# A change to a kernel

A Trainium2 kernel in Tile for eight cores. Each change is traced through the code before it is run; then its result is given, and at the end why.

## The inputs

From the reference program:

~~~python
D_MODEL = 1024
BATCH = 1
SEQ = 512
DEPTH = 2
CHUNK = 64
N_MIXERS = 2
N_A = (DEPTH + 1) // 2
N_B = DEPTH // 2
FOX_HEADS = 16
FOX_HEAD_DIM = D_MODEL // FOX_HEADS
Q_BLOCK = 128
RNN_WIDTH = (4 * D_MODEL // 3) // 128 * 128
RNN_BLOCKS = 16
RNN_BLOCK_W = RNN_WIDTH // RNN_BLOCKS
CONV_WIDTH = 4
RG_C = 8.0
D_FF = (8 * D_MODEL // 3 + 255) // 256 * 256
RMS_EPS = 1e-6
kernel_name = "fox_rglru_macaron_hybrid"
_drawn_inputs = setup_float32
def setup_float32(seed: int = 0) -> dict:
    key = jax.random.key(0)
    ks = jax.random.split(key, 24)
    D, R = D_MODEL, RNN_WIDTH
    a0 = jax.random.uniform(ks[20], (N_B, R), jnp.float32, 0.9, 0.999)
    s0 = a0 ** (1.0 / RG_C)
    return {
        "x": jax.random.normal(ks[0], (BATCH, SEQ, D), jnp.float32),
        "ffn1_norm": _gain(ks[1], (DEPTH, D)),
        "ffn1_w_gu": _normal(ks[2], (DEPTH, D, 2 * D_FF), D),
        "ffn1_w_down": _normal(ks[3], (DEPTH, D_FF, D), D_FF),
        "mix_norm": _gain(ks[4], (DEPTH, D)),
        "ffn2_norm": _gain(ks[5], (DEPTH, D)),
        "ffn2_w_gu": _normal(ks[6], (DEPTH, D, 2 * D_FF), D),
        "ffn2_w_down": _normal(ks[7], (DEPTH, D_FF, D), D_FF),
        "fox_w_in": _normal(ks[8], (N_A, D, 3 * D + FOX_HEADS), D),
        "fox_b_f": 2.0 + 0.5 * jax.random.normal(ks[9], (N_A, FOX_HEADS), jnp.float32),
        "fox_w_out": _normal(ks[10], (N_A, D, D), D),
        "lru_w_in": _normal(ks[11], (N_B, D, 2 * R), D),
        "lru_conv_w": _normal(ks[12], (N_B, CONV_WIDTH, R), CONV_WIDTH),
        "lru_conv_b": 0.02 * jax.random.normal(ks[13], (N_B, R), jnp.float32),
        "lru_w_a": _normal(ks[14], (N_B, RNN_BLOCKS, RNN_BLOCK_W, RNN_BLOCK_W), RNN_BLOCK_W),
        "lru_b_a": 0.02 * jax.random.normal(ks[15], (N_B, R), jnp.float32),
        "lru_w_i": _normal(ks[16], (N_B, RNN_BLOCKS, RNN_BLOCK_W, RNN_BLOCK_W), RNN_BLOCK_W),
        "lru_b_i": 0.02 * jax.random.normal(ks[17], (N_B, R), jnp.float32),
        "lru_lambda": jnp.log(s0) - jnp.log1p(-s0),
        "lru_w_out": _normal(ks[18], (N_B, R, D), R),
        "final_norm": _gain(ks[19], (D,)),
    }
def setup_float32(seed=0):
    import zlib
    import numpy as np
    out = dict(_drawn_inputs(seed))
    spreads = {}
    factors = {'lru_b_a': 34.257, 'lru_b_i': 21.804}
    for name, (base, spread) in spreads.items():
        noise = np.random.default_rng([zlib.crc32(name.encode()), seed]).standard_normal(out[name].shape)
        drawn = base * np.exp(spread * noise) if base else spread * noise
        out[name] = __import__('jax').numpy.asarray(drawn.astype(out[name].dtype))
    for name, factor in factors.items():
        out[name] = (out[name] * factor).astype(out[name].dtype)
    return out
def setup_inputs():
    return {k: jnp.asarray(v).astype(jnp.bfloat16) for k, v in setup_float32(0).items()}
~~~

## The kernel

This version passes the check below. Parts that the changes do not touch are left out, as marked.

~~~python
import random
import concourse.bass as bass
from concourse import mybir
from contextlib import ExitStack
BF = mybir.dt.bfloat16
F32 = mybir.dt.float32
ALU = mybir.AluOpType
ACT = mybir.ActivationFunctionType
AX = mybir.AxisListType
RG = [list(range(8))]
SH = ("core_a", "core_b", "hbm")
D = 1024
DT = 8
T = 512
NH = 4
H = T // NH
NB = H // 128
TC = H // 8
FE = DT * TC
F = 352
DFF = 2816
FT = [(0, 128), (128, 128), (256, 96)]
RW = 1280
CW = 160
BW = 80
EAGER = 13.0
SPREAD = 2.5
GU = 3
DN = 2
MS = 2
NEG = -1.0e30
EPS = 1e-6
DELTA = 0.05
STAG = 2
BOOST = 16
SEED = 42362
AMP = 0.0
NOISE = 0.5
FILL = 0.8
GAPT = 0.06
OFFS = ()
PSUM_SUM = ()
def input_shard_spec():
    return {
        "ffn1_w_down": (None, SH, None),
        "ffn2_w_down": (None, SH, None),
        "fox_b_f": (None, SH),
        "fox_w_out": (None, SH, None),
        "lru_conv_w": (None, None, SH),
        "lru_conv_b": (None, SH),
        "lru_w_a": (None, SH, None, None),
        "lru_b_a": (None, SH),
        "lru_w_i": (None, SH, None, None),
# ... lines 54 to 57 left out
class Ten:
    def __init__(self, pool, space, shape, dt, name, tag, bufs, prev=None):
        self.prev = prev
        self.pool, self.space, self.shape, self.dt = pool, space, list(shape), dt
        self.name, self.tag, self.bufs = name, tag or name, bufs
        self.real = None
        self.acc = []
        self.left = 0
        self.last = 0.0
        self.placed = False
    def get(self):
        if self.real is None:
            self.real = self.pool.tile(self.shape, self.dt, name=self.name, tag=self.tag, bufs=self.bufs)
        return self.real
    def __getitem__(self, idx):
# ... lines 73 to 75 left out
        for d, n in enumerate(self.shape):
            i = idx[d] if d < len(idx) else slice(None)
            if isinstance(i, int):
                reg.append((i, i + 1))
# ... lines 80 to 84 left out
class View:
    def __init__(self, ten, reg, chain, ext):
        self.ten, self.reg, self.chain, self.ext = ten, reg, chain, ext
    def _with(self, name, a, k, ext):
        return View(self.ten, self.reg, self.chain + [(name, a, k)], ext)
    def rearrange(self, *a, **k):
        n = 1
        for e in self.ext[1:]:
            n *= e
        return self._with("rearrange", a, k, [self.ext[0], n])
    def unsqueeze(self, d):
        return self._with("unsqueeze", (d,), {}, self.ext)
    def broadcast_to(self, shape):
        return self._with("broadcast_to", (shape,), {}, list(shape))
    def __getitem__(self, idx):
        ext = []
        for d, n in enumerate(self.ext):
            a, b, _ = (idx[d] if d < len(idx) else slice(None)).indices(n)
            ext.append(b - a)
        return self._with("__getitem__", (idx,), {}, ext)
    def get(self):
        v = self.ten.get()
        for name, a, k in self.chain:
            v = getattr(v, name)(*a, **k)
        return v
    @property
    def fe(self):
        n = 1
        for e in self.ext[1:]:
            n *= e
        return n
def real(v):
    return v.get() if isinstance(v, View) else v
class Op:
    __slots__ = ("i", "eng", "cost", "fn", "preds", "succs", "prio", "tset", "tens", "news", "npred", "ready", "start", "h", "g", "b",
                 "end", "kind", "inst", "lat", "tag", "cols", "nfill")
class Recorder:
    def __init__(self, nc, tc):
        self.nc, self.tc = nc, tc
        self.ops = []
        self.pslots = {}
        self.h = self.g = self.b = 0
        self.filler = None
    def ten(self, pool, space, shape, dt, name, tag=None, bufs=1, fifo=False):
        key = (id(pool), tag or name)
        t = Ten(pool, space, shape, dt, name, tag, bufs, self.pslots.get(key) if fifo else None)
        self.pslots[key] = t
        return t
    def add(self, eng, cost, fn, outs, ins, kind="op", tset=None, lat=0.13, after=()):
        op = Op()
        op.i, op.eng, op.cost, op.fn, op.kind, op.tset, op.lat = len(self.ops), eng, cost, fn, kind, tset, lat
        preds = set(o.i for o in after)
        op.tens = []
        op.h, op.g, op.b = self.h, self.g, self.b
        for views, w in ((ins, False), (outs, True)):
            for v in views:
                if not isinstance(v, View):
# ... lines 142 to 145 left out
                for oi, reg, ow in t.acc:
                    if not (w or ow) or oi == op.i:
                        continue
                    if t.space == "PSUM" or all(a < d and c < b for (a, b), (c, d) in zip(reg, v.reg)):
                        preds.add(oi)
        for views, w in ((ins, False), (outs, True)):
            for v in views:
                if isinstance(v, View):
# ... lines 154 to 160 left out
    def schedule(self, delta, stag, boost, seed=0, amp=0.0, noise=0.0, offs=()):
# ... lines 162 to 164 left out
        for o in ops:
            for p in o.preds:
                ops[p].succs.append(o)
            for t in o.tens:
                t.placed, t.left, t.last = False, 0, 0.0
        for o in ops:
            for t in o.tens:
                t.left += 1
        extra = {"coll": 0.8, "coll1": 1.5, "dma": 1.8}
        for o in reversed(ops):
            o.prio = o.cost + extra.get(o.kind, 0.0) + max([s.prio + (o.lat if (o.eng != "PE" or s.eng != "PE") else 0.0) for s in o.succs],
                                  default=0.0)
        rng = random.Random(seed)
# ... lines 178 to 185 left out
        free = {}
# ... lines 187 to 197 left out
        while len(order) < n:
# ... lines 199 to 257 left out
            if o.kind == "dma":
                free[o.eng] = est + 0.06
                s = max(dma_free, est + 0.9)
                dma_free = s + o.cost
                end = s + o.cost + 0.9
                loaded += o.cost
                free[o.eng] = max(est + 0.38, s - 2.2) if loaded < EAGER else s + o.cost * (SPREAD - 1.0)
            elif o.kind in ("coll", "coll1"):
                w = 0.0 if o.kind == "coll" else 0.7
                free[o.eng] = est + 0.12 + w
                s = max(dma_free, est + 0.45 + w)
                dma_free = s + o.cost
                end = s + o.cost + 0.35
            elif o.eng == "PE":
                slow = 1.0 if cols.get(int(est / tick) - 1, 0.0) >= 3060 else 1.63
# ... lines 273 to 279 left out
                cols[w] = cols.get(w, 0.0) + o.cols
                end = est + o.cost * slow
                free[o.eng] = pe_end = end
            else:
                end = est + o.cost
                free[o.eng] = end
            o.end = end
# ... lines 287 to 297 left out
            order.append(o)
        self.order = sorted(order, key=lambda o: (o.start, o.i))
        self.span = max(o.end for o in order)
        self.load = load
    def issue(self):
        load = self.load
        if -1 in load:
            self.nc.scalar.preload_act_table_set(load[-1])
        for o in self.order:
            for _ in range(o.nfill):
                self.filler()
            o.inst = o.fn()
            if o.i in load:
                self.nc.scalar.preload_act_table_set(load[o.i])
            if o.kind == "dma" and o.tens and any(t.acc[0][0] == o.i or o.succs for t in o.tens):
                ref = None
                for p in self.order:
                    if p.start > o.start:
                        break
                    if p.kind == "op" and p.inst is not None and p.eng in ("PE", "DVE") and p.end <= o.start + 0.2 and (
                            ref is None or p.end > ref.end):
                        ref = p
                if ref is not None and o.start > 8.0:
                    self.tc.add_manual_dep(o.inst.ins, ref.inst.ins.name,
                                           mybir.DependencyInfo(mybir.DependencyClass.Sync, mybir.DependencyReason.DATA),
                                           reason="pace the weight loads")
SETS = {
    "Silu": ["silu_and_others"],
    "Gelu_apprx_tanh": ["gelu_apprx_tanh_and_others"],
    "Exp": ["natural_log_exp_and_others"],
    "Ln": ["natural_log_exp_and_others"],
}
class Eng:
    def __init__(self, rec, name, eng):
        self.rec, self.name, self.eng = rec, name, eng
    def __getattr__(self, op):
        def call(*a, **k):
            return self.record(op, a, k)
        return call
    def record(self, op, a, k):
# ... lines 338 to 351 left out
        if op == "activation":
# ... lines 353 to 355 left out
            if nm == "Tanh":
                tset = TANH
        cost = self.cost(op, outs[0], ins, k)
        def fn():
            return getattr(self.eng, op)(*[real(v) for v in a], **{key: real(v) for key, v in k.items()})
        op_ = self.rec.add(self.name, cost, fn, outs, ins, tset=tset, lat=0.2 if self.name == "PE" else 0.13)
        if self.name == "PE":
            op_.cols = outs[0].fe * ins[0].ext[0] / 128.0
        return op_
    def cost(self, op, out, ins, k):
        n = out.fe if out.ten.space == "SBUF" or op != "tensor_reduce" else out.fe
        allv = [out] + ins
# ... lines 368 to 372 left out
        if self.name == "ACT":
            c = 0.055 + n / 1200.0 + (0.09 if "accum_out" in k else 0.0) + (0.042 if op == "activation" else 0.0)
            if isinstance(k.get("bias"), View):
                c += 0.05
            if op == "mul" and len(ins) > 1:
                c += 0.09
            return c
# ... lines 380 to 392 left out
        if self.name == "POOL":
            if op in ("memset", "affine_select"):
                return 0.03 + n * 0.0017
            if "mhalf" in [v.ten.name for v in ins]:
                return 0.35 + 0.165 * n
            return 0.1 + n * 0.0021
        raise AssertionError(self.name)
class PEng(Eng):
    def mm(self, n, rhs):
        return max(0.027, n * 0.000525) if rhs.ten.dt == BF else 0.1
    def group(self, calls):
        outs = [c[0] for c in calls]
        ins = [v for c in calls for v in c[1:3]]
        cost = 0.0
        for c in calls:
            n = c[0].fe
            cost += self.mm(n, c[2])
        if calls[0][0].fe < 32:
            cost += 0.12 if len(calls) > 1 else 0.09
        def fn():
            r = None
            for o, l, m, st, sp in calls:
                r = self.eng.matmul(real(o), real(l), real(m), start=st, stop=sp, skip_group_check=True)
            return r
        op = self.rec.add("PE", cost, fn, outs, ins, lat=0.2)
        op.tag = len(calls)
        op.cols = sum(c[0].fe * c[1].ext[0] / 128.0 for c in calls)
        return op
TANH = ["gelu_apprx_tanh_and_others", "silu_and_others"]
class Pool:
    def __init__(self, rec, pool, space, bufs):
        self.rec, self.pool, self.space, self.bufs = rec, pool, space, bufs
    def tile(self, shape, dt, name, tag=None, bufs=None, fifo=False):
        return self.rec.ten(self.pool, self.space, shape, dt, name, tag, bufs or self.bufs, fifo)
def kernel(tc, ins, outs):
    nc = tc.nc
    rec = Recorder(nc, tc)
    V, S = Eng(rec, "DVE", nc.vector), Eng(rec, "ACT", nc.scalar)
    G, PE = Eng(rec, "POOL", nc.gpsimd), PEng(rec, "PE", nc.tensor)
# ... lines 432 to 434 left out
    with ExitStack() as es:
        cst = Pool(rec, es.enter_context(tc.sbuf_pool(name="cst", bufs=1)), "SBUF", 1)
        wp = Pool(rec, es.enter_context(tc.sbuf_pool(name="wp", bufs=1)), "SBUF", 1)
        ap = Pool(rec, es.enter_context(tc.sbuf_pool(name="ap", bufs=2)), "SBUF", 2)
        ps = Pool(rec, es.enter_context(tc.psum_pool(name="ps", bufs=2)), "PSUM", 2)
        def load(dst, src, cost):
            return rec.add("SP", cost, lambda: nc.sync.dma_start(out=real(dst), in_=src), [dst], [], kind="dma")
        idf = cst.tile([128, 128], F32, name="idf")
        G.memset(idf[:], 0.0)
        G.affine_select(out=idf[:], in_=idf[:], compare_op=ALU.not_equal, fill=1.0, base=0,
                        pattern=[[-1, 128]], channel_multiplier=1)
        idb = cst.tile([128, 128], BF, name="idb")
        V.tensor_copy(idb[:], idf[:])
        nidb = cst.tile([128, 128], BF, name="nidb")
        V.tensor_scalar(nidb[:], idf[:], -1.0, None, ALU.mult)
        tri = cst.tile([128, 128], F32, name="tri")
        G.memset(tri[:], 1.0)
        G.affine_select(out=tri[:], in_=tri[:], compare_op=ALU.is_ge, fill=0.0, base=0,
                        pattern=[[1, 128]], channel_multiplier=-1)
        mq = cst.tile([128, 128], BF, name="mq")
        G.memset(mq[:], 0.0)
        G.affine_select(out=mq[:], in_=mq[:], compare_op=ALU.is_ge, fill=NEG, base=0,
                        pattern=[[-1, 128]], channel_multiplier=1)
        mk = cst.tile([128, 128], BF, name="mk")
        G.memset(mk[:], 0.0)
        G.affine_select(out=mk[:], in_=mk[:], compare_op=ALU.is_ge, fill=NEG, base=0,
                        pattern=[[1, 128]], channel_multiplier=-1)
        onesf = cst.tile([128, 128], F32, name="onesf")
        V.memset(onesf[:], 1.0)
        onesb = cst.tile([128, 128], BF, name="onesb")
        V.memset(onesb[:], 1.0)
        inv = cst.tile([128, 1], BF, name="inv")
        V.memset(inv[:], 1.0 / D)
        mhalf = cst.tile([128, 4], F32, name="mhalf")
        V.memset(mhalf[:], -0.5)
        warm = cst.tile([128, 128], BF, name="warm")
        wps = ps.tile([128, 128], F32, name="wps", tag="wps", bufs=1)
        def filler():
            nc.tensor.matmul(real(wps[:]), real(warm[:]), real(warm[:]), start=True, stop=True, skip_group_check=True)
        rec.filler = filler
        xr = cst.tile([128, 4, D], BF, name="xr")
        gains = cst.tile([128, 7, DT], BF, name="gains")
        graw0 = cst.tile([2, D], BF, name="graw0")
        graw = cst.tile([5, D], BF, name="graw")
        xo = cst.tile([64, D], BF, name="xo")
        wgu, wdn = {}, {}
        def load_x(t):
            load(xr[:, t, :], x_in[0, t * 128:(t + 1) * 128, :], 0.78)
        def load_gu(i, wg_d, l):
            g = wp.tile([128, DT, 2, F], BF, name=f"wgu{i}", tag="wgu", bufs=3)
            wgu[i] = g
            for kk in range(0, DT, 2):
                for u in range(2):
                    load(g[:, kk:kk + 2, u, :],
                         wg_d[l, kk * 128:(kk + 2) * 128, bass.ds(pid * F + u * DFF, F)].rearrange(
                             "(k p) f -> p k f", p=128), 0.546)
        def load_dn(i, wd_d, l):
            d = wp.tile([128, 3, D], BF, name=f"wdn{i}", tag="wdn", bufs=3)
            wdn[i] = d
            for j, (f0, fn) in enumerate(FT):
                load(d[:fn, j, :], wd_d[l, f0:f0 + fn, :], 0.78)
# ... lines 496 to 501 left out
        load_dn(0, ins["ffn1_w_down"], 0)
        for h in range(NH):
            load(xo[h * TC:(h + 1) * TC, :], x_in[0, bass.ds(pid * TC + h * H, TC), :], 0.2)
        load(graw[0:2, :], ins["mix_norm"][:, :], 0.012)
        load(graw[2:4, :], ins["ffn2_norm"][:, :], 0.012)
        load(graw[4:5, :], ins["final_norm"][:].rearrange("(o d) -> o d", o=1), 0.012)
        wfq = wp.tile([128, DT, 2, 128], BF, name="wfq")
        wfv = wp.tile([128, DT, 130], BF, name="wfv")
# ... lines 510 to 518 left out
        wfo = wp.tile([128, D], BF, name="wfo")
        load(wfo[:], ins["fox_w_out"][0], 0.78)
        bfb = cst.tile([128, 2], BF, name="bfb")
        load(bfb[:], ins["fox_b_f"][0:1, :].broadcast_to([128, 2]), 0.06)
        load_gu(1, ins["ffn2_w_gu"], 0)
        load_dn(1, ins["ffn2_w_down"], 0)
        load_gu(2, ins["ffn1_w_gu"], 1)
        load_dn(2, ins["ffn1_w_down"], 1)
        wli = wp.tile([128, DT, 2, CW], BF, name="wli")
# ... lines 528 to 532 left out
        wla = wp.tile([BW + 1, 2, 2, BW], BF, name="wla")
        cw = cst.tile([BW + 1, 2, 4, BW + 1], BF, name="cw")
        G.memset(cw[:].rearrange("p a b c -> p (a b c)"), 0.0)
        for b in range(2):
            G.tensor_copy(cw[64:BW + 1, b, 3, BW:BW + 1], idb[64:BW + 1, BW:BW + 1])
        for u, nm in enumerate(("a", "i")):
            load(wla[0:BW, :, u, :], ins["lru_w_" + nm][0].rearrange("b c d -> c b d"), 0.142)
            load(wla[BW:BW + 1, :, u, :], ins["lru_b_" + nm][0:1, :].rearrange("o (b c) -> o b c", b=2), 0.01)
        load(cw[BW:BW + 1, :, 3, 0:BW], ins["lru_conv_b"][0:1, :].rearrange("o (b c) -> o b c", b=2), 0.01)
        wlo = wp.tile([BW, 2, D], BF, name="wlo")
        load(wlo[:], ins["lru_w_out"][0].rearrange("(b c) d -> c b d", b=2), 0.965)
        lraw = cst.tile([8, CW], BF, name="lraw")
# ... lines 545 to 549 left out
        def bank(tag, shape, dt=F32):
            return ps.tile(shape, dt, name=tag, tag=tag, bufs={"gu": GU, "dn": DN, "ms": MS}[tag])
        for src, i0, n in ((graw0, 0, 2), (graw, 2, 5)):
            gps = bank("ms", [128, DT, 8], BF)
            for k in range(DT):
                PE.transpose(gps[:, k, 0:n], src[:, k * 128:(k + 1) * 128], idb[0:n, 0:n])
            V.tensor_copy(gains[:, i0:i0 + n, :], gps[:, :, 0:n].rearrange("p k i -> p i k"))
        GI = [0, 2, 4, 1, 3, 5, 6]
        xres = []
        def make_res():
            rp = bank("ms", [128, DT, 64], BF)
            for k in range(DT):
                PE.transpose(rp[:, k, :], xo[:, k * 128:(k + 1) * 128], idb[0:64, 0:64])
            for h in range(NH):
                xt = ap.tile([128, TC, DT], F32, name=f"xres{h}", bufs=2)
                V.tensor_copy(xt[:], rp[:, :, h * TC:(h + 1) * TC].rearrange("p k c -> p c k"))
                xres.append(xt)
        def first_norm(h):
            hh = ap.tile([128, DT, H], BF, name=f"h0_{h}", bufs=1)
            for t2 in range(NB):
                t = h * NB + t2
                ss = ap.tile([128, 1], F32, name="ss")
                sqj = ap.tile([128, D], BF, name="sqj", bufs=1)
                S.activation(sqj[:], xr[:, t, :], ACT.Square, accum_out=ss[:])
                vs = ap.tile([128, 1], F32, name="vs")
                V.tensor_scalar(vs[:], ss[:], 1.0 / D, EPS, ALU.mult, ALU.add)
                rs = ap.tile([128, 1], F32, name="rs0")
                G.tensor_tensor(rs[:], vs[:], mhalf[:, 0:1], ALU.pow)
                xs = ap.tile([128, D], BF, name="xs")
                V.tensor_scalar(xs[:], xr[:, t, :], rs[:], None, ALU.mult)
                tp = bank("dn", [128, DT, 128], BF)
                for k in range(DT):
                    PE.transpose(tp[:, k, :], xs[:, k * 128:(k + 1) * 128], idb[:])
                V.tensor_tensor(hh[:, 0:4, t2 * 128:(t2 + 1) * 128], tp[:, 0:4, :],
                                gains[:, 0, 0:4].unsqueeze(2).broadcast_to([128, 4, 128]), ALU.mult)
                for k in range(4, DT):
                    S.mul(hh[:, k, t2 * 128:(t2 + 1) * 128], tp[:, k, :], gf[:, k:k + 1])
            return lambda k: hh[:, k, :]
        gf = cst.tile([128, DT], F32, name="gf")
        V.tensor_copy(gf[:], gains[:, 0, :])
        last = [[] for _ in range(NH)]
        def send(h, box, i, dst, src, cost, first=None, **kw):
            def fn():
                if first is not None:
                    with tc.collective(replica_groups=RG, shared_outs=[real(o) for o in first], sems=len(first),
                                       stream=h + 1) as cc:
                        box["cc"] = cc
                        inc = cc.remote_dma_broadcast_einops(real(dst), real(src), remote_sem=cc.sems[i], **kw)
                else:
                    cc = box["cc"]
                    inc = cc.remote_dma_broadcast_einops(real(dst), real(src), remote_sem=cc.sems[i], **kw)
                cc.wait_inc(cc.sems[i], inc, acquire=[real(dst)])
            after = [box["op"]] if first is None else list(last[h])
            op = rec.add("POOL", cost, fn, [dst] + (list(first) if first else []), [src], after=after,
                         kind="coll1" if first else "coll")
            if first:
                last[h] = []
                box["op"] = op
            last[h].append(op)
        def exchange(h, part, scale, i):
            gi = GI[i + 1]
            recv = ap.tile([128, 8, FE], BF, name=f"recv{h}", bufs=1)
            hg = ap.tile([128, 8, TC, DT], BF, name=f"hg{h}", bufs=1)
            box = {}
            send(h, box, 0, recv[:], part[:].rearrange("p s c k -> p s (c k)"), max(2.91 / NH, 1.456),
                 first=[recv[:], hg[:]], rearrange="R p S f -> S p R f")
            xn = ap.tile([128, TC, DT], F32, name=f"xres{h}", bufs=2)
            xnf = xn[:].rearrange("p c k -> p (c k)")
            if i in PSUM_SUM:
                sm = bank("ms", [128, FE])
                PE.group([(sm[:], idb[:], recv[:, r, :], r == 0, r == 7) for r in range(8)])
                V.scalar_tensor_tensor(xnf, sm[:], scale, xres[h][:].rearrange("p c k -> p (c k)"), ALU.mult, ALU.add)
            else:
                a4 = ap.tile([128, 4, FE], BF, name="a4")
                V.tensor_tensor(a4[:], recv[:, 0:4, :], recv[:, 4:8, :], ALU.add)
                a2 = ap.tile([128, 2, FE], BF, name="a2")
                V.tensor_tensor(a2[:], a4[:, 0:2, :], a4[:, 2:4, :], ALU.add)
                x1 = ap.tile([128, FE], F32, name="x1")
                V.scalar_tensor_tensor(x1[:], a2[:, 0, :], scale, xres[h][:].rearrange("p c k -> p (c k)"), ALU.mult, ALU.add)
                V.scalar_tensor_tensor(xnf, a2[:, 1, :], scale, x1[:], ALU.mult, ALU.add)
            xres[h] = xn
            sq = ap.tile([128, TC, DT], BF, name="sq")
            G.tensor_tensor(sq[:], xn[:], xn[:], ALU.mult)
            xg = ap.tile([128, TC, DT], F32, name="xg")
            V.tensor_tensor(xg[:], xn[:], gains[:, gi, :].unsqueeze(1).broadcast_to([128, TC, DT]), ALU.mult)
            mp = bank("ms", [TC, 1])
            PE.group([(mp[:], sq[:, :, k], inv[:], k == 0, k == DT - 1) for k in range(DT)])
            vs = ap.tile([TC, 1], F32, name="vsx", bufs=4)
            V.tensor_scalar(vs[:], mp[:], EPS, None, ALU.add)
            rs = ap.tile([TC, 1], BF, name="rsx", bufs=4)
            G.tensor_tensor(rs[:], vs[:], mhalf[0:TC, 0:1], ALU.pow)
            bp = bank("ms", [128, TC])
            PE.group([(bp[:], rs[:].broadcast_to([TC, 128]), idb[0:TC, 0:TC], True, True)])
            hn = ap.tile([128, TC, DT], BF, name=f"hn{h}", bufs=1)
            V.tensor_tensor(hn[:], xg[:], bp[:].unsqueeze(2).broadcast_to([128, TC, DT]), ALU.mult)
            send(h, box, 1, hg[:].rearrange("p r c k -> p r (c k)"), hn[:].rearrange("p c k -> p (c k)"),
                 max(2.91 / NH, 1.456), repeat="R p f -> S p R f")
            n = 8 // NB
            tok = lambda k, t2: hg[:, t2 * n:(t2 + 1) * n, :, k].rearrange("p r c -> p (r c)")
            rhs = lambda k: hg[:, :, :, k].rearrange("p r c -> p (r c)")
            rhs.tok = tok
            return rhs
        def down(h, lhs, rhs, kt):
            part = ap.tile([128, 8, TC, DT], BF, name=f"part{h}", bufs=1)
            U = 512 // H
            nb = DT // U
            banks = [bank("dn", [128, U, H]) for _ in range(nb)]
            for j in range(kt):
                for b in range(nb):
                    PE.group([(banks[b][:, u, :], lhs(j, b * U + u), rhs(j), j == 0 and u == 0, j == kt - 1)
                              for u in range(U)])
            for b in range(nb):
                dst = part[:, :, :, U * b:U * b + U]
                src = banks[b][:].rearrange("p u (s c) -> p s c u", s=8)
                if b % 2 == 0:
                    S.copy(dst, src)
                else:
                    V.tensor_copy(dst, src)
            return part
        def ffn(h, i, hb):
            g, d = wgu[i], wdn[i]
            rhs = hb
            act = ap.tile([128, 3, H], BF, name=f"act{h}", bufs=1)
            banks = [bank("gu", [128, 2, 256]) for _ in FT]
            def mm(j, u, k):
                f0, fn = FT[j]
                return (banks[j][:fn, u, 0:H], g[:, k, u, f0:f0 + fn], rhs(k), k == 0 and u == 0, k == DT - 1)
            if i == 0 and h == 0:
                for k in range(DT):
                    PE.group([mm(j, u, k) for j in range(3) for u in range(2)])
            else:
                for j in range(3):
                    for u in range(2):
                        PE.group([mm(j, u, k) for k in range(4)])
                        PE.group([mm(j, u, k) for k in range(4, 8)])
            for j, (f0, fn) in enumerate(FT):
                b = banks[j]
                sg = ap.tile([128, H], BF, name="sg", bufs=3)
                S.activation(sg[:fn], b[:fn, 0, 0:H], ACT.Silu)
                V.tensor_tensor(act[:fn, j, :], b[:fn, 1, 0:H], sg[:fn], ALU.mult)
            return down(h, lambda j, m: d[:FT[j][1], j, m * 128:(m + 1) * 128], lambda j: act[:FT[j][1], j, :], 3)
        qh = [cst.tile([66, T], BF, name=f"qh{e}") for e in range(2)]
        kh = [cst.tile([66, T], BF, name=f"kh{e}") for e in range(2)]
        nfa = cst.tile([128, 4, 2], F32, name="nfa")
        va = cst.tile([128, 4, 2, 128], BF, name="va")
        G.memset(va[:].rearrange("p a b c -> p (a b c)"), 1.0)
        for e in range(2):
            G.memset(qh[e][64:66, :], 1.0)
        ls = cst.tile([128, 4, 2], F32, name="ls")
        lsum = cst.tile([128, 4, 2], F32, name="lsum")
        V.memset(lsum[:, 0, :], 0.0)
        def fox(h, hb):
            rhs, lhs_t = hb, hb.tok
            c0 = h * H
            T0 = h * NB
            qk = bank("gu", [128, 2, 256])
            for u in range(2):
                PE.group([(qk[:, u, 0:H], wfq[:, k, u, :], rhs(k), k == 0 and u == 0, k == DT - 1) for k in range(DT)])
            for e in range(2):
                p0 = e * 64
                S.mul(qh[e][0:64, c0:c0 + H], qk[p0:p0 + 64, 0, 0:H], 0.125)
                V.tensor_copy(kh[e][0:64, c0:c0 + H], qk[p0:p0 + 64, 1, 0:H])
            vb = bank("gu", [128, NB, 130])
            for t2 in range(NB):
                PE.group([(vb[:, t2, :], lhs_t(k, t2), wfv[:, k, :], k == 0 and t2 == 0, k == DT - 1) for k in range(DT)])
            z = ap.tile([128, NB, 2], F32, name="z", bufs=4)
            V.tensor_tensor(z[:], vb[:, :, 128:130], bfb[:].unsqueeze(1).broadcast_to([128, NB, 2]), ALU.add)
            az = ap.tile([128, NB, 2], F32, name="az", bufs=4)
            V.tensor_scalar(az[:], z[:], -80.0, None, ALU.max)
            zm = ap.tile([128, NB, 2], F32, name="zm", bufs=4)
            V.tensor_scalar(zm[:], z[:], 80.0, 0.0, ALU.add, ALU.min)
            ez = ap.tile([128, NB, 2], F32, name="ez", bufs=4)
            S.activation(ez[:], az[:], ACT.Exp, scale=-1.0)
            lz = ap.tile([128, NB, 2], F32, name="lz", bufs=4)
            S.activation(lz[:], ez[:], ACT.Ln, bias=1.0)
            V.tensor_tensor(ls[:, T0:T0 + NB, :], zm[:], lz[:], ALU.subtract)
            for t in range(T0, T0 + NB):
                if t + 1 < 4:
                    V.tensor_tensor(lsum[:, t + 1, :], lsum[:, t, :], ls[:, t, :], ALU.add)
            for t2 in range(NB):
                S.copy(va[:, T0 + t2, 0, 0:64], vb[:, t2, 0:64])
                V.tensor_copy(va[:, T0 + t2, 1, 64:128], vb[:, t2, 64:128])
            fb = bank("ms", [128, NB, 2])
            PE.group([(fb[:], tri[:], ls[:, T0:T0 + NB, :], True, False), (fb[:], onesf[:], lsum[:, T0:T0 + NB, :], False, True)])
            nf = nfa[:, T0:T0 + NB, :]
            n2 = ap.tile([128, NB, 2, 2], BF, name="n2", bufs=4)
            V.tensor_scalar(n2[:, :, :, 0], fb[:], -1.0, None, ALU.mult)
            V.tensor_scalar(nf, fb[:], -1.0, None, ALU.mult)
            V.tensor_tensor(n2[:, :, :, 1], nf, n2[:, :, :, 0], ALU.subtract)
            rb = bank("ms", [2, 2, NB, 128], BF)
            for e in range(2):
                for t2 in range(NB):
                    PE.transpose(rb[:, e, t2, :], n2[:, t2, e, :], idb[:])
            for e in range(2):
                V.tensor_copy(kh[e][64:66, c0:c0 + H], rb[:, e, :, :].rearrange("p t c -> p (t c)"))
            mx = {}
            for t2 in range(NB):
                qt = T0 + t2
                n = (qt + 1) * 128
                for e in range(2):
                    sb = bank("dn", [128, T])
                    PE.group([(sb[:, n - 128:n], idb[:], mq[:], True, False),
                              (sb[:, 0:n], qh[e][:, qt * 128:(qt + 1) * 128], kh[e][:, 0:n], False, True)])
                    m = ap.tile([128, 1], F32, name="m", bufs=4)
                    V.tensor_reduce(m[:], sb[:, 0:n], AX.X, ALU.max)
                    dm = ap.tile([128, 128], BF, name="dm", bufs=4 * NB)
                    V.tensor_scalar(dm[:], nidb[:], m[:], None, ALU.mult)
                    mx[t2, e] = dm
            ot = ap.tile([128, H], BF, name=f"ot{h}", bufs=1)
            for e in range(2):
                nk = T0 + NB
                pt = ap.tile([128, 4, H], BF, name="pt")
                for kt in range(nk):
                    r = kt - T0
                    q0 = max(0, r) * 128
                    sb = bank("dn", [128, H])
                    calls = [(sb[:, q0:H], kh[e][0:64, kt * 128:(kt + 1) * 128], qh[e][0:64, c0 + q0:c0 + H], True, False)]
                    if r >= 0:
                        calls.append((sb[:, q0:q0 + 128], idb[:], mk[:], False, False))
                    for t2 in range(max(0, r), NB):
                        calls.append((sb[:, t2 * 128:(t2 + 1) * 128], onesb[:], mx[t2, e][:],
                                      False, True))
                    PE.group(calls)
                    S.activation(pt[:, kt, q0:H], sb[:, q0:H], ACT.Exp, bias=nfa[:, kt, e:e + 1])
                ob = bank("gu", [128, H])
                order = list(range(T0)) + list(range(T0, nk)) if T0 else list(range(nk))
                for n_, kt in enumerate(order):
                    q0 = max(0, kt - T0) * 128
                    PE.group([(ob[:, q0:H], va[:, kt, e, :], pt[:, kt, q0:H], n_ == 0, n_ == nk - 1)])
                rc = ap.tile([128, H], F32, name="rc")
                o0, s0 = (0, 64) if e == 0 else (64, 0)
                S.activation(rc[o0:o0 + 64, :], ob[s0:s0 + 64, :], ACT.Ln)
                S.activation(rc[o0:o0 + 64, :], rc[o0:o0 + 64, :], ACT.Exp, scale=-1.0)
                V.tensor_tensor(ot[o0:o0 + 64, :], ob[o0:o0 + 64, :], rc[o0:o0 + 64, :], ALU.mult)
            return down(h, lambda j, m: wfo[:, m * 128:(m + 1) * 128], lambda j: ot[:], 1)
        lv = cst.tile([BW, 2, 8], F32, name="lv")
        c4 = cst.tile([BW, 2], F32, name="c4")
        recb = cst.tile([BW + 1, 2, 3 + T], BF, name="recb")
        tiny = cst.tile([128, 1], F32, name="tiny")
        V.memset(tiny[:], 2.0 ** -60)
        hs = cst.tile([BW, 2, T], F32, name="hs")
        def lru_prep():
            lp = bank("ms", [BW, 2, 8], BF)
            for b in range(2):
                PE.transpose(lp[:, b, :], lraw[:, b * BW:(b + 1) * BW], idb[0:8, 0:8])
            V.tensor_copy(lv[:], lp[:])
            V.memset(recb[64:BW + 1, :, :], 1.0)
            V.memset(recb[0:BW, :, 0:3], 0.0)
            for b in range(2):
                for j in range(4):
                    V.tensor_scalar(cw[0:BW, b, j, 0:BW], idb[0:BW, 0:BW], lv[:, b, j:j + 1], None, ALU.mult)
            lam = lv[:, :, 7]
            al = cst.tile([BW, 2], F32, name="al")
            S.activation(al[:], lam, ACT.Abs)
            u = cst.tile([BW, 2], F32, name="lu")
            S.activation(u[:], al[:], ACT.Exp, scale=-1.0)
            w = cst.tile([BW, 2], F32, name="lw")
            V.tensor_scalar(w[:], u[:], 1.0, None, ALU.add)
            dd = cst.tile([BW, 2], F32, name="ld")
            V.tensor_scalar(dd[:], w[:], -1.0, None, ALU.add)
            z0 = cst.tile([BW, 2], F32, name="lz0")
            V.tensor_scalar(z0[:], dd[:], 0.0, None, ALU.is_equal)
            V.tensor_tensor(dd[:], dd[:], z0[:], ALU.add)
            V.reciprocal(dd[:], dd[:])
            lw = cst.tile([BW, 2], F32, name="llw")
            S.activation(lw[:], w[:], ACT.Ln)
            V.tensor_tensor(lw[:], lw[:], dd[:], ALU.mult)
            V.tensor_tensor(lw[:], lw[:], z0[:], ALU.add)
            V.tensor_tensor(lw[:], lw[:], u[:], ALU.mult)
            mn = cst.tile([BW, 2], F32, name="lmn")
            V.tensor_scalar(mn[:], lam, -1.0, 0.0, ALU.mult, ALU.max)
            V.tensor_tensor(mn[:], mn[:], lw[:], ALU.add)
            V.tensor_scalar(c4[:], mn[:], -2.0, None, ALU.mult)
        def lru(h, hb):
            rhs = hb
            c0 = h * H
            rb = bank("gu", [BW, 2, 256])
            for b in range(2):
                PE.group([(rb[:, b, 0:H], wli[:, k, 1, b * BW:(b + 1) * BW], rhs(k), k == 0 and b == 0, k == DT - 1)
                          for k in range(DT)])
            V.tensor_copy(recb[0:BW, :, 3 + c0:3 + c0 + H], rb[:, :, 0:H])
            gb = bank("gu", [BW, 2, 256])
            for b in range(2):
                PE.group([(gb[:, b, 0:H], wli[:, k, 0, b * BW:(b + 1) * BW], rhs(k), k == 0 and b == 0, k == DT - 1)
                          for k in range(DT)])
            def t32(nm):
                return ap.tile([BW, 2, H], F32, name=nm, bufs=2, fifo=True)
            y = ap.tile([BW, 2, H], BF, name="y", fifo=True)
            xc = ap.tile([BW + 1, 2, H], BF, name="xc", fifo=True)
            w, tl, a, v, q, ge = [t32(n) for n in ("w", "tl", "a", "v", "q", "ge")]
            S.activation(ge[:], gb[:, :, 0:H], ACT.Gelu_apprx_tanh)
            cv = bank("gu", [BW + 1, 2, 256])
            PE.group([(cv[:, b, 0:H], cw[:, b, j, :], recb[:, b, j + c0:j + c0 + H], j == 0 and b == 0, j == 3)
                      for b in range(2) for j in range(4)])
            V.tensor_copy(xc[:], cv[:, :, 0:H])
            th = ap.tile([BW, 2, 2, H], F32, name="th", fifo=True)
            if H == 128:
                rg = bank("dn", [BW, 2, 2, H])
                PE.group([(rg[:, u, b, :], wla[:, b, u, :], xc[:, b, :], b == 0 and u == 0, True)
                          for u in range(2) for b in range(2)])
                S.activation(th[:], rg[:], ACT.Tanh, scale=0.5)
            else:
                for u in range(2):
                    rg = bank("dn", [BW, 2, H])
                    PE.group([(rg[:, b, :], wla[:, b, u, :], xc[:, b, :], b == 0, True) for b in range(2)])
                    S.activation(th[:, u, :, :], rg[:], ACT.Tanh, scale=0.5)
            for b in range(2):
                V.tensor_scalar(w[:, b, :], th[:, 0, b, :], 1.0, c4[:, b:b + 1], ALU.add, ALU.mult)
            S.activation(tl[:], w[:], ACT.Tanh)
            S.activation(a[:], w[:], ACT.Exp, scale=2.0)
            S.activation(v[:], tl[:], ACT.Ln, bias=tiny[0:BW, :], scale=-1.0)
            S.activation(v[:], v[:], ACT.Exp, scale=0.5)
            V.scalar_tensor_tensor(q[:], th[:, 1, :, :], 1.0, xc[0:BW, :, :], ALU.add, ALU.mult)
            V.scalar_tensor_tensor(q[:], a[:], 1.0, q[:], ALU.add, ALU.mult)
            V.tensor_tensor(q[:], q[:], v[:], ALU.mult)
            for b in range(2):
                V.tensor_tensor_scan(hs[:, b, c0:c0 + H], a[:, b, :], q[:, b, :],
                                     0.0 if h == 0 else hs[:, b, c0 - 1:c0], ALU.mult, ALU.add)
            V.scalar_tensor_tensor(y[:], hs[:, :, c0:c0 + H], 0.5, ge[:], ALU.mult, ALU.mult)
            return down(h, lambda j, m: wlo[:, j, m * 128:(m + 1) * 128], lambda j: y[:, j, :], 2)
        def finish(h, hb):
            for t2 in range(NB):
                t = h * NB + t2
                tp = bank("dn", [128, DT, 128], BF)
                for k in range(DT):
                    PE.transpose(tp[:, k, :], hb.tok(k, t2), idb[:])
                yo = ap.tile([128, DT, 128], BF, name="yo")
                V.tensor_copy(yo[:, 0:4, :], tp[:, 0:4, :])
                S.copy(yo[:, 4:8, :], tp[:, 4:8, :])
                store(out[0, t * 128:(t + 1) * 128, :], yo[:].rearrange("p k c -> p (k c)"), 0.78)
        def store(dst, src, cost):
            rec.add("SP", cost, lambda: nc.sync.dma_start(out=dst, in_=real(src)), [], [src], kind="dma")
        hb = []
        for h in range(NH):
            rec.h = h
            hb.append(first_norm(h))
# ... lines 886 to 888 left out
        stages = [
            (lambda h, b: ffn(h, 0, b), 0.5),
            (fox, 1.0),
            (lambda h, b: ffn(h, 1, b), 0.5),
            (lambda h, b: ffn(h, 2, b), 0.5),
            (lru, 1.0),
            (lambda h, b: ffn(h, 3, b), 0.5),
        ]
        lru_prep()
        for i, (fn, sc) in enumerate(stages):
            rec.g = i + 1
            for h in range(NH):
                rec.h = h
                part = fn(h, hb[h])
                rec.b = 1
                hb[h] = exchange(h, part, sc, i)
                rec.b = 0
        rec.g = 7
        for h in range(NH):
            rec.h = h
            finish(h, hb[h])
        rec.schedule(DELTA, STAG, BOOST, SEED, AMP, NOISE, OFFS)
        E_ = mybir.EngineType
        with tc.manual_schedule():
            nc.vector.memset(real(warm[:]), 0.0)
            rec.issue()
~~~

## The check

Each version is built for the chip and then run in the instruction-level simulator with its race detector on. The run must end, and the outputs must be finite and agree with the reference within bounds. A version can fail by a data race, a semaphore race, a deadlock, NaN or inf, wrong values, a read of memory that it has not written, or a refusal by the build. The simulator fills memory that was never written with NaN and refuses most reads of bytes that still belong to an earlier tile. Tile gives a tile its slot at its first write; tiles of one tag take their slots in the order in which the code first writes them, while other ready work may be reordered; a deadlock over slots is found when the kernel is built.

## Change 1, to the kernel above

~~~diff
--- before.py
+++ after.py
@@ -30,12 +30,12 @@
 MS = 2
 NEG = -1.0e30
 EPS = 1e-6
-DELTA = 0.05
-STAG = 2
-BOOST = 16
-SEED = 42362
+DELTA = 0.02
+STAG = 3
+BOOST = 30
+SEED = 0
 AMP = 0.0
-NOISE = 0.5
+NOISE = 0.0
 FILL = 0.8
 GAPT = 0.06
 OFFS = ()
@@ -408,7 +408,7 @@
             n = c[0].fe
             cost += self.mm(n, c[2])
         if calls[0][0].fe < 32:
-            cost += 0.12 if len(calls) > 1 else 0.09
+            cost += 0.04
         def fn():
             r = None
             for o, l, m, st, sp in calls:
@@ -632,14 +632,16 @@
             G.tensor_tensor(sq[:], xn[:], xn[:], ALU.mult)
             xg = ap.tile([128, TC, DT], F32, name="xg")
             V.tensor_tensor(xg[:], xn[:], gains[:, gi, :].unsqueeze(1).broadcast_to([128, TC, DT]), ALU.mult)
-            mp = bank("ms", [TC, 1])
-            PE.group([(mp[:], sq[:, :, k], inv[:], k == 0, k == DT - 1) for k in range(DT)])
-            vs = ap.tile([TC, 1], F32, name="vsx", bufs=4)
+            sk = ap.tile([128, TC], BF, name="sk", bufs=4)
+            V.tensor_reduce(sk[:], sq[:], AX.X, ALU.add)
+            mp = bank("ms", [128, 1])
+            PE.group([(mp[:], sk[:].unsqueeze(1).broadcast_to([128, 128 // TC, TC]), inv[:], True, True)])
+            vs = ap.tile([128, 1], F32, name="vsx", bufs=4)
             V.tensor_scalar(vs[:], mp[:], EPS, None, ALU.add)
-            rs = ap.tile([TC, 1], BF, name="rsx", bufs=4)
-            G.tensor_tensor(rs[:], vs[:], mhalf[0:TC, 0:1], ALU.pow)
+            rs = ap.tile([128, 1], BF, name="rsx", bufs=4)
+            G.tensor_tensor(rs[:], vs[:], mhalf[:, 0:1], ALU.pow)
             bp = bank("ms", [128, TC])
-            PE.group([(bp[:], rs[:].broadcast_to([TC, 128]), idb[0:TC, 0:TC], True, True)])
+            PE.group([(bp[:], rs[:].broadcast_to([128, 128]), idb[:, 0:TC], True, True)])
             hn = ap.tile([128, TC, DT], BF, name=f"hn{h}", bufs=1)
             V.tensor_tensor(hn[:], xg[:], bp[:].unsqueeze(2).broadcast_to([128, TC, DT]), ALU.mult)
             send(h, box, 1, hg[:].rearrange("p r c k -> p r (c k)"), hn[:].rearrange("p c k -> p (c k)"),
@@ -688,13 +690,14 @@
                 S.activation(sg[:fn], b[:fn, 0, 0:H], ACT.Silu)
                 V.tensor_tensor(act[:fn, j, :], b[:fn, 1, 0:H], sg[:fn], ALU.mult)
             return down(h, lambda j, m: d[:FT[j][1], j, m * 128:(m + 1) * 128], lambda j: act[:FT[j][1], j, :], 3)
-        qh = [cst.tile([66, T], BF, name=f"qh{e}") for e in range(2)]
-        kh = [cst.tile([66, T], BF, name=f"kh{e}") for e in range(2)]
-        nfa = cst.tile([128, 4, 2], F32, name="nfa")
+        qh = [cst.tile([67, T], BF, name=f"qh{e}") for e in range(2)]
+        kh = [cst.tile([67, T], BF, name=f"kh{e}") for e in range(2)]
+        n3 = cst.tile([128, 4, 2, 64], BF, name="n3")
+        G.memset(n3[:].rearrange("p a b c -> p (a b c)"), 0.0)
         va = cst.tile([128, 4, 2, 128], BF, name="va")
         G.memset(va[:].rearrange("p a b c -> p (a b c)"), 1.0)
         for e in range(2):
-            G.memset(qh[e][64:66, :], 1.0)
+            G.memset(qh[e][64:67, :], 1.0)
         ls = cst.tile([128, 4, 2], F32, name="ls")
         lsum = cst.tile([128, 4, 2], F32, name="lsum")
         V.memset(lsum[:, 0, :], 0.0)
@@ -731,17 +734,19 @@
                 V.tensor_copy(va[:, T0 + t2, 1, 64:128], vb[:, t2, 64:128])
             fb = bank("ms", [128, NB, 2])
             PE.group([(fb[:], tri[:], ls[:, T0:T0 + NB, :], True, False), (fb[:], onesf[:], lsum[:, T0:T0 + NB, :], False, True)])
-            nf = nfa[:, T0:T0 + NB, :]
-            n2 = ap.tile([128, NB, 2, 2], BF, name="n2", bufs=4)
-            V.tensor_scalar(n2[:, :, :, 0], fb[:], -1.0, None, ALU.mult)
-            V.tensor_scalar(nf, fb[:], -1.0, None, ALU.mult)
-            V.tensor_tensor(n2[:, :, :, 1], nf, n2[:, :, :, 0], ALU.subtract)
-            rb = bank("ms", [2, 2, NB, 128], BF)
+            nf = ap.tile([128, NB, 2], F32, name="nf", bufs=4)
+            r1 = ap.tile([128, NB, 2], F32, name="r1", bufs=4)
+            nn = lambda u: n3[:, T0:T0 + NB, :, u]
+            V.tensor_scalar(nn(0), fb[:], -1.0, None, ALU.mult)
+            V.tensor_scalar(nf[:], fb[:], -1.0, None, ALU.mult)
+            V.tensor_tensor(nn(1), nf[:], nn(0), ALU.subtract)
+            V.tensor_tensor(r1[:], nf[:], nn(0), ALU.subtract)
+            V.tensor_tensor(nn(2), r1[:], nn(1), ALU.subtract)
+            rb = bank("ms", [128, NB, 128], BF)
+            for t2 in range(NB):
+                PE.transpose(rb[:, t2, :], n3[:, T0 + t2, :, :].rearrange("p e c -> p (e c)"), idb[:])
             for e in range(2):
-                for t2 in range(NB):
-                    PE.transpose(rb[:, e, t2, :], n2[:, t2, e, :], idb[:])
-            for e in range(2):
-                V.tensor_copy(kh[e][64:66, c0:c0 + H], rb[:, e, :, :].rearrange("p t c -> p (t c)"))
+                V.tensor_copy(kh[e][64:67, c0:c0 + H], rb[64 * e:64 * e + 3, :, :].rearrange("p t c -> p (t c)"))
             mx = {}
             for t2 in range(NB):
                 qt = T0 + t2
@@ -763,14 +768,14 @@
                     r = kt - T0
                     q0 = max(0, r) * 128
                     sb = bank("dn", [128, H])
-                    calls = [(sb[:, q0:H], kh[e][0:64, kt * 128:(kt + 1) * 128], qh[e][0:64, c0 + q0:c0 + H], True, False)]
+                    calls = [(sb[:, q0:H], kh[e][:, kt * 128:(kt + 1) * 128], qh[e][:, c0 + q0:c0 + H], True, False)]
                     if r >= 0:
                         calls.append((sb[:, q0:q0 + 128], idb[:], mk[:], False, False))
                     for t2 in range(max(0, r), NB):
                         calls.append((sb[:, t2 * 128:(t2 + 1) * 128], onesb[:], mx[t2, e][:],
                                       False, True))
                     PE.group(calls)
-                    S.activation(pt[:, kt, q0:H], sb[:, q0:H], ACT.Exp, bias=nfa[:, kt, e:e + 1])
+                    S.activation(pt[:, kt, q0:H], sb[:, q0:H], ACT.Exp)
                 ob = bank("gu", [128, H])
                 order = list(range(T0)) + list(range(T0, nk)) if T0 else list(range(nk))
                 for n_, kt in enumerate(order):
@@ -909,6 +914,6 @@
             finish(h, hb[h])
         rec.schedule(DELTA, STAG, BOOST, SEED, AMP, NOISE, OFFS)
         E_ = mybir.EngineType
-        with tc.manual_schedule():
+        with tc.manual_schedule(), nc.allow_low_precision(reason="sums of eight squares, rounded once"):
             nc.vector.memset(real(warm[:]), 0.0)
             rec.issue()
~~~

### Trace

**1. Hunks in order.**
- Constants: DELTA, STAG, BOOST, SEED and NOISE change. They reach only `rec.schedule`.
- `group` cost: the surcharge for narrow outputs becomes 0.04. It is a modelled time only.
- `exchange`: new tile `sk` [128,16] BF (tag `sk`, 4 slots). `mp`, `vs`, `rs` grow from 16 to 128 partitions, and eight matmuls become one. Tag `ms` is used as before.
- `qh`, `kh` go from 66 to 67 rows; `nfa` goes; `n3` [128,4,2,64] BF is added with a memset; the ones memset covers 64:67.
- `fox`: tiles `nf`, `r1` replace `n2`; `rb` becomes [128,NB,128] in `ms`; rows 64:67 of `kh` are copied.
- The probability matmul uses all 67 rows; the Exp loses its bias.
- `allow_low_precision` wraps the issue.

**2. Constants and cost.** Could a new order break a data dependency? `add` collects predecessors from `t.acc` by region overlap, and for PSUM by tile. `self.order` is sorted by start and then index. The semaphores come from Tile on whatever order is issued. Collectives keep `after=` links: the second send follows `last[h]`, and the first sets `box["op"]`.
The slot accounting in `schedule` is partly left out, so a slot cycle cannot be fully excluded from the printed lines. What is printed (`t.left`, `t.last`, `t.placed`, and `prev` for fifo tiles) shows that placement is tracked when an order is chosen. No fault follows from this.

**3. `sk` and `mp`.** T=512, NH=4, so H=128, NB=1, TC=16. `sq` is [128,16,8]; reducing over X gives [128,16], which is the shape of `sk`. `G.tensor_tensor(sq[:]...)` writes all of `sq` first. The reduce writes BF; is that refused? The issue runs inside `nc.allow_low_precision(...)`, and `o.fn()` is called from `rec.issue()` inside that block, so the flag covers the build of this instruction.

The stationary operand is `sk[:].unsqueeze(1).broadcast_to([128, 8, 16])`. `unsqueeze` leaves `ext` unchanged and `broadcast_to` sets it to [128,8,16], so the `cols` code reads `ext[0]`=128. The real pattern has partition step one row, then step 0 count 8, then step 1 count 16: 128 columns, within the array. Partitions come from dim 0, as the Trainium skill's SBUF page requires. Output row p is the sum over 128 partitions of `sk[:, p % 16]`/1024, and `mp` is [128,1]. Row 0, row 17 (token 1) and row 127 (token 15) are all written. Flags `True, True` overwrite, so no old value is added. Whether the builder takes a three-dimensional stationary operand is not shown by a printed line; the skill gives operands several element dims after the partition, which fits this one.

**4. `rs` and `bp`.** `vs` [128,1] reads `mp` on the vector engine, which may read PSUM. GpSimd reads only `vs` and `mhalf[:, 0:1]`, both SBUF, 128 rows; `mhalf` is memset over [128,4]. Is the sum in `bp` now 8 times too large, with 128 rows contracted instead of 16? `bp[m,n]` = sum over k of `rs[k]*idb[k,n]`, n<16. `idb` is the 128-row identity, so `idb[k,n]` is 1 only for k=n; rows 16..127 give zero. They hold finite values, since step 3 wrote all rows. The result is `rs[n]`, as before. The question closes at `idb[:, 0:TC]`.

Precision: eight squares rounded to BF, their sum rounded to BF again, then averaged over 128 partitions in fp32. The rounding errors are about 2^-9 each and partly cancel, while `rs` itself was already BF.

**5. `n3` and `rb`.** G's memset clears [128, 512 elements]. For h=0, T0=0: `nn(0)`, `nn(1)`, `nn(2)` write columns 0,1,2 of `n3[:, 0, :, :]` for both e; h=2 uses T0=2, h=3 uses T0=3. Columns 3..63 keep zero, so the transpose reads no unwritten bytes. Region overlap orders the memset before the writes and the writes before the transpose.

Values: hi = bf16(nf), mid = bf16(nf-hi), `r1` = nf-hi, lo = bf16(r1-mid). Their sum holds nf to about 24 bits. `fb` is the only PSUM input of each instruction; `nf` and `nn` are SBUF starting at partition 0, so their quadrants match.

The transpose of [128,(2·64)] puts (e,u) on row 64e+u. `rb` is 256 bytes per partition, within a bank. The Trainium skill's PSUM page warns that 2-byte transposes write pairs; 128 contiguous columns form aligned pairs.

**6. Copy into `kh`.** For e=0 the input is rows 0:3 and the output rows 64:67; for e=1 the input is 64:67. Both starts are quadrant boundaries and three rows fit. Shapes are [3,128] on each side. Rows 0:64 are written by `V.tensor_copy(kh[e][0:64...])`; `qh` rows 64:67 are set to 1.0 over all T and 0:64 by `S.mul`. Every one of the 67 rows has a writer.

**7. Score matmuls.** The row-max pass contracts 67 rows: q·k plus nf of the key. The probability pass now contracts the same 67 rows, with keys as output rows, so output [key, q] gets nf[key]. Formerly `bias=nfa[:, kt, e]` added that same number per key. Is it doubled or lost? The bias argument is removed in the same hunk, so it is added once. For h=3, kt=0, `kh[e][:, 0:128]` was written by h=0; for kt=3, by h=3 itself. Neither is unwritten.

The first call has `start` True over q0:H with r≤0 giving q0=0 (NB=1), so all 128 columns are started; mask and max terms accumulate. The max term uses BF of m, common to numerator and row sum, so it cancels. Exp without a bias is a form already present, as `ez`, with a float default. No remaining line names `nfa`.

**8. Space.** `n3` adds 1 KiB per partition; the small tiles about replace `n2` and `nfa`. PSUM stays at 3+2+2+1 = 8 banks. Tags `sk`, `nf`, `r1` have four slots, one use per h in each stage that uses them (`nf` and `r1` only in `fox`), and each is read by a chain that does not return to its own writer.

**9. Weighing.** No printed line leads to a fault. The riskiest new access is the 67-row contraction, closed by the `kh[e][64:67, ...]` copy and the `G.memset(qh[e][64:67, :], 1.0)`. Open risks are the step-0 stationary pattern and a slot cycle under the new order. The forecast is a pass.

Verdict before the run: it passes the check (chance of passing: 84 in 100).

### Result

The version was refused by the build.

~~~text
AssertionError: matmul: the stationary operand (lhsT) lowers to [[16, 128], [0, 8], [1, 16]], which must be a [K, M] pattern with exactly one free dimension (got 3 dims including the partition dim); slice or rearrange lhsT so its free dims merge (the compiler back end: "RHS AP can only have one free dimension")
~~~

## Trying a fix

The message wants a stationary operand with one free dimension. It names `sk[:].unsqueeze(1).broadcast_to([128, 128 // TC, TC])` in the `mp` group. `[16, 128]` is the partition dimension of a 16-element row, `[0, 8]` is the repeat with 128 // TC = 8, and `[1, 16]` is the row itself: three dimensions. Step 3 wrote out this pattern and left its acceptance open. A step of 0 and a step of 1 cannot merge here, but eight copies that lie in memory can. A vector copy into a contiguous [128, 8, 16] tile, read as 128 columns, supplies them. It keeps the single matmul and the 128 rows of `mp`, `vs` and `rs`. `rs[:].broadcast_to([128, 128])` and `hb.tok` each have one free dimension, and no other printed stationary operand has this slip.

~~~diff
--- before.py
+++ after.py
@@ -636,5 +636,7 @@
             V.tensor_reduce(sk[:], sq[:], AX.X, ALU.add)
             mp = bank("ms", [128, 1])
-            PE.group([(mp[:], sk[:].unsqueeze(1).broadcast_to([128, 128 // TC, TC]), inv[:], True, True)])
+            skr = ap.tile([128, 128 // TC, TC], BF, name="skr", bufs=4)
+            V.tensor_copy(skr[:], sk[:].unsqueeze(1).broadcast_to([128, 128 // TC, TC]))
+            PE.group([(mp[:], skr[:].rearrange("p r c -> p (r c)"), inv[:], True, True)])
             vs = ap.tile([128, 1], F32, name="vsx", bufs=4)
             V.tensor_scalar(vs[:], mp[:], EPS, None, ALU.add)
~~~

The tile's rows are contiguous, so `(r c)` merges to one dimension of 128 with step 1. The copy writes all 128 columns before the matmul reads them, and the values are unchanged. `skr` adds 4 slots of 256 bytes, 1 KiB per partition. The remaining risks are a slot cycle under the changed schedule and a second refusal in the `fox` lines, which the build may not have reached. Neither shows in the printed code. Chance of passing: 82 in 100.

The patched version passed the check.

The run confirms that the build takes `skr` as one free dimension and that the whole kernel, the `fox` lines included, passes; it was not run on a chip. The patch cures the fault for the check. It gives up no part of the change, but adds one vector copy per exchange. Loading `sk[:]` into 16 rows of `mp`, with `vs`, `rs` and `bp` narrowed to match, was another place to mend, untested here.

## Why change 1 failed

The rule comes from the message: a stationary operand is a [K, M] pattern with one free dimension after merging. Two free dimensions, each of more than one element, merge only when the outer step equals the inner step times the inner count; here that would be 1 × 16 = 16, and the outer step is 0. Before the change, `sq[:, :, k]` had one free dimension of step 8, and `rs[:].broadcast_to([TC, 128])` repeated along its only one.

On a chip. The build refuses this version, so no program exists and nothing reaches a chip.

The trace in hindsight. The forecast was wrong. Step 3 derived the right pattern ("step 0 count 8, then step 1 count 16") and raised the right question, then leaned on "the skill gives operands several element dims after the partition, which fits this one". That assumed that the general operand layout on the SBUF page also fits the weight operand. The printed code offered a warning: the stationary operands that passed, such as `sq[:, :, k]`, `wfq[:, k, u, :]` and the old `rs` broadcast, each have one free dimension. The builder's exact rule for lhsT appears only in the message.

Step 9 listed the "step-0 stationary pattern" as an open risk, yet forecast a pass at 84. Its sentence "No printed line leads to a fault" was false: the line of the `mp` group does. The closing of `bp` in step 4 holds. Step 2 misread the links of the sends, without effect on the result: by `after = [box["op"]] if first is None else list(last[h])` the second send follows `box["op"]`, and it is the first send of an exchange that follows `last[h]`.

To carry over. When a change broadcasts or reshapes a matmul's stationary operand, write out its step and count pairs and check that the free dims merge into one; a step-0 repeat in front of a longer run does not.
